# A change to a kernel

A Trainium2 kernel in raw Bass. Each change is traced through the code before it is run; then its result is given, and at the end why.

## The inputs

From the reference program:

~~~python
D_MODEL = 1024
BATCH = 1
SEQ = 512
DEPTH = 2
D_MIX = D_MODEL
W_CONV = D_MIX // 4
W_GLA = D_MIX // 4
W_MLA = D_MIX // 4
W_CFM = D_MIX // 4
SC_WIDTH = 3
GLA_HEADS = 4
GLA_DV = W_GLA // GLA_HEADS
GLA_DK = GLA_DV // 2
GLA_LOWRANK = 16
GLA_TAU = 16.0
GLA_CHUNK = 64
MLA_HEADS = 4
MLA_V_DIM = W_MLA // MLA_HEADS
MLA_NOPE = 64
MLA_ROPE = 32
MLA_Q_RANK = 256
MLA_KV_RANK = 128
ROPE_BASE = 10000.0
Q_BLOCK = 128
CFM_WIDTH = 31
D_FF = 2816
FFN_CONV_WIDTH = 3
DN_ALPHA = (2.0 * DEPTH) ** 0.25
DN_BETA = (8.0 * DEPTH) ** -0.25
EPS = 1e-5
SPLIT_SIZES = (
    W_CONV, W_CONV, W_CONV,
    GLA_HEADS * GLA_DK, GLA_HEADS * GLA_DK, W_GLA, W_GLA,
    GLA_LOWRANK, GLA_LOWRANK,
    MLA_Q_RANK, MLA_KV_RANK, MLA_ROPE,
    2 * W_CFM,
)
D_IN = sum(SPLIT_SIZES)
DEPTH_2 = 1
CTX_LEN = 256
GRID_W = 64
MIX_W = 2 * D_MODEL
SSD_HEADDIM = 64
SSD_W = 3 * MIX_W // 4
SSD_HEADS = SSD_W // SSD_HEADDIM
SSD_GROUPS = 4
SSD_HPG = SSD_HEADS // SSD_GROUPS
SSD_STATE = 128
def setup_inputs(seed=0):
    out = dict(first_inputs(seed))
    for name, value in second_inputs(seed + 1).items():
        if name != "x":
            out[name + "_2"] = value
    return out
def setup_inputs(seed=0):
    import zlib
    import numpy as np
    out = dict(_drawn_inputs(seed))
    spreads = {}
    factors = {'b_gla_a': 8.0,
     'g_gla_head': 6.704,
     'g_mla_q': 6.305,
     'g_mla_kv': 4.272,
     'g_cfm_ln': 5.17,
     'b_cfm_ln': 4.92,
     'g_branch': 3.417,
     'ctx_2': 7.158,
     'c_ctx_2': 8.0,
     'b_mod_2': 2.88,
     'norm1_w_2': 5.312,
     'norm2_w_2': 3.384,
     'conv_b_2': 21.996,
     'd_skip_2': 35.232,
     'ssd_norm_w_2': 6.205,
     'pool_scale_2': 2.799,
     'router_b_2': 6.975,
     'b1_2': 24.877,
     'b2_2': 64.0,
     'final_norm_w_2': 8.148}
    for name, (base, spread) in spreads.items():
        noise = np.random.default_rng([zlib.crc32(name.encode()), seed]).standard_normal(out[name].shape)
        drawn = base * np.exp(spread * noise) if base else spread * noise
        out[name] = jnp.asarray(drawn.astype(out[name].dtype))
    for name, factor in factors.items():
        out[name] = (out[name] * factor).astype(out[name].dtype)
    return out
~~~

## The kernel

This version passes the check below. Parts that the changes do not touch are left out, as marked.

~~~python
from contextlib import ExitStack
import numpy as np
import concourse.bass as bass
from concourse import mybir
P = 128
T = 512
TB = T // P
D = 1024
KD = D // P
DEPTH = 2
D_FF = 2816
KF = D_FF // P
# ... lines 13 to 15 left out
NOPE = 64
ROPE = 32
# ... lines 18 to 32 left out
SSD_HEADS = GROUPS * HPG
HEAD_W = 64
SSD_W = SSD_HEADS * HEAD_W
GW = HPG * HEAD_W
XC = SSD_W // P
# ... lines 38 to 56 left out
TWO_PI = 2.0 * np.pi
# ... lines 58 to 69 left out
BLOCK2_COLS = [("cond", 16), ("b_mod", 48), ("norm1_w", 8), ("norm2_w", 8), ("final_w", 8),
               ("conv_w", SSD_TAPS * (XC + 2 * GROUPS)), ("conv_b", XC + 2 * GROUPS), ("ssd_norm_w", XC), ("pool_scale", 4)]
ROWS = [("dt_bias", DT_W), ("a_log", DT_W), ("d_skip", SSD_HEADS), ("router_b", EXPERTS)]
CONST_COLS = [("ident", P), ("ones", P), ("ones_d", P), ("ones_mix", P), ("heads64", P), ("upto", P), ("after", P),
              ("inv_freq", 1), ("eps", 1), ("sin_sign", 1), ("eps2", 1), ("before", P), ("from", P), ("pool_share", len(POOL_WINDOWS) * GRID_W)]
# ... lines 75 to 98 left out
    def up(self, *names):
        self.n += 1
        for name in names:
            self.note(*name)
        return 1
# ... lines 104 to 107 left out
def build(nc, io, marks, found):
    with ExitStack() as ctx:
# ... lines 110 to 113 left out
        pe_done, act_done, dve_done = sem("pe_done"), sem("act_done"), sem("dve_done")
        moe_pe_done, moe_act_done, moe_dve_done = sem("moe_pe_done"), sem("moe_act_done"), sem("moe_dve_done")
# ... lines 116 to 137 left out
        bank_pairs = [ctx.enter_context(nc.psum_tensor(f"bank{i}", [P, 1024], F32)) for i in range(4)]
# ... lines 139 to 160 left out
        def const(name):
            a, n = CONST_AT[name]
            return consts[:, a:a + n]
# ... lines 164 to 222 left out
        xtok = rows(TB, SSD_W)
        btok = rows(TB, GROUPS * P)
        y_start = place[0]
        xctx = rows(CB, SSD_W)
        bctx = rows(CB, GROUPS * P)
        place[0] = y_start
        ytok = rows(TB, SSD_W)
        states = rows(2, SSD_W)
        xw_at = place[0]
        xw, xs = region(SSD_W), region(SSD_W)
# ... lines 233 to 236 left out
        dt_raw, dt, la, cs, ecs, etot = (rows(NB, DT_W) for _ in range(6))
        wdec = dt_raw
        yoffs = [a[:, i, 0:GW] for a in (turn_tables, rstd) for i in range(2)]
        rs_tok = sb("rs_tok", [P, TB])
        probe = sb("probe", [P, 1])
# ... lines 242 to 249 left out
        sumsq = sb("sumsq", [P, TB])
        mixed = work[:, 0:(XC + 4) * T].rearrange("p (c t) -> p c t", t=T)
# ... lines 252 to 307 left out
        def when(*name):
            return marks[name][1] if marks is not None else 1
# ... lines 310 to 320 left out
        def bank_of(*name):
            return banks[marks[("bank",) + name][1] if marks is not None else 0]
        @block.sync
        def _(sp):
# ... lines 325 to 373 left out
        def _(pool):
# ... lines 375 to 389 left out
            pool.wait_ge(pe_done, when("full", "yt", XC - 1))
# ... lines 391 to 400 left out
            for half in range(2):
                r = slice(half * 32, half * 32 + 32)
                nc.gpsimd.tensor_copy(two_idents[r, :], const("ident")[r, r]).then_inc(pool_done, did.up())
            pool.wait_ge(pool_done, did.n)
            pool.wait_ge(pe_done, when("full", "out2", KD - 1))
# ... lines 406 to 421 left out
            def block_of(i, ahead):
                e = pool.value_load(table[0:1, 0, bass.ds(i + ahead, 1)], min_val=0, max_val=EXPERTS - 1)
                return e, pool.value_load(table[0:1, 1, bass.ds(i + ahead, 1)], min_val=0, max_val=TB - 1)
# ... lines 425 to 476 left out
        def _(pe):
            did = Count("pe", found)
            state = {"job": 0, "tile": 0, "pending": 0, "stream": 0, "mod": 0}
            holder = [None] * 8
            def bank(*name):
                b = state["job"] % 8
                state["job"] += 1
                if holder[b] is not None:
                    pe.wait_ge(*reached("free", *holder[b]))
                holder[b] = name
                found[("bank",) + name] = ("bank", b)
                return banks[b]
            def mm(out, l, r, start, stop, *full):
                ins = nc.tensor.matmul(out, l, r, start=start, stop=stop)
                if full:
                    ins.then_inc(pe_done, did.up(("full",) + full))
                elif state["pending"]:
                    ins.then_inc(s_used, state["pending"])
                    state["pending"] = 0
            def loaded(index):
                n = state["tile"]
                state["tile"] += 1
# ... lines 499 to 501 left out
            def tile():
                if state["stream"] == MOD_AT:
                    state["stream"] += 6 * KD
                state["stream"] += 1
                return loaded(state["stream"] - 1)
            def modulation(part):
                out = bank("mod", part)
                first, n = MOD_PARTS[part]
                assert state["mod"] == first
                pe.wait_ge(act_done, when("csil"))
                for m in range(n):
                    w = loaded(MOD_AT + first + m).rearrange("p (k m) -> p k m", m=P)
                    for k in range(KD):
                        mm(out[:, 2 * m:2 * m + 2], w[:, k, :], csil[:, 2 * k:2 * k + 2], k == 0, k == KD - 1,
                           *(("mod", part) if (m, k) == (n - 1, KD - 1) else ()))
                    used()
                state["mod"] += n
            def used(n=1):
                state["pending"] += n
            def chunks(name, lhs, rhs, n, m=P, width=T, ready=None):
                out = bank(*name)
                for k in range(n):
                    if ready:
                        pe.wait_ge(*reached(*ready, k))
                    mm(out[0:m, 0:width], lhs(k), rhs(k), k == 0, k == n - 1, *(name if k == n - 1 else ()))
            def norm(tag, src, at, n, ones, center=True, width=T):
                if center and tag[0] == "in":
                    out = bank("mean", tag)
                    for k in range(n):
                        pe.wait_ge(s_x[k // 2], 16)
                        mm(out[:], ones, src[:, k, :], k == 0, k == n - 1, *(("mean", tag) if k == n - 1 else ()))
                if center and tag[0] == "cfm":
                    pe.wait_ge(dve_done, when("norm_in", tag))
                    chunks(("mean", tag), lambda k: ones, lambda k: src[:, k, :], n)
                if ("mean", tag) in MOD_PARTS:
                    modulation(("mean", tag))
                chunks(("var", tag), lambda k: ones, lambda k: squares(width)[:, at + k, :], n, width=width,
# ... lines 539 to 541 left out
            def running(kind, tag, src, k, ready):
                if k == 0:
                    state[kind] = bank(kind, tag)
                pe.wait_ge(*reached(*ready, k))
                mm(state[kind][:], ones_d, src[:, k, :], k == 0, k == KD - 1, *((kind, tag) if k == KD - 1 else ()))
# ... lines 547 to 553 left out
            def token_values(l, first):
                if first == 0:
                    state["gv"] = [loaded(in_layer + GV_TILE + i).rearrange("p (k m) -> p k m", m=MIX) for i in range(2)]
                w0, w1 = state["gv"]
                for b in range(first, first + 2):
                    out = bank("gv", l, b)
                    for k in range(KD):
                        mm(out[:, 0:MIX], hT[:, k, b * P:(b + 1) * P], (w0 if k < 4 else w1)[:, k % 4, :],
# ... lines 562 to 565 left out
            ident, ones, ones_mix, ones_d = const("ident"), const("ones"), const("ones_mix"), const("ones_d")
            norm(("in",), xT, 0, KD, ones_d)
            for l in range(DEPTH):
                in_layer = state["stream"]
# ... lines 570 to 572 left out
                norm(("kv", l), sq, 0, 1, ones, center=False)
# ... lines 574 to 576 left out
                state["stream"] = in_layer + len(PROJ) + 2
# ... lines 578 to 583 left out
                for b in range(TB):
                    mm(bank("mv", l, b)[:, 0:MIX], ckv[:, b * P:(b + 1) * P], wkv[:, MIX:2 * MIX], True, True,
# ... lines 586 to 598 left out
                def values(name, vals, probs_of, h):
                    o = DV * (h % 2)
                    out = bank(*name)
                    for s in range(TB):
                        mm(out[o:o + DV, :], vals[:, s, h * DV:(h + 1) * DV], probs_of(s), s == 0, s == TB - 1,
# ... lines 604 to 609 left out
                for i in range(HEADS * TB):
# ... lines 611 to 615 left out
                    out = bank("turn", l, i)
# ... lines 617 to 628 left out
                for j in range(TB):
                    for d in range(2):
                        pe.wait_ge(dve_done, when("kdec", l, j, d))
                        out = bank("gdiag", l, j, d)
                        for i in range(NSUB):
                            mm(out[:, i * 64:(i + 1) * 64], kdec[:, d, i, :], qdiag[:, d, j, i * 64:(i + 1) * 64],
# ... lines 635 to 642 left out
                    for h in range(HEADS):
                        out = bank("goff", l, j, h)
                        hp = slice(DK * h, DK * (h + 1))
                        if j > 0:
                            mm(out[:, 0:j * P], khat[hp, 1, j % 2, :], qhat[hp, 1, j % 2, 0:j * P], True, True,
                               *(("goff", l, j, h) if j == TB - 1 else ()))
                        if j < TB - 1:
                            mm(out[:, (j + 1) * P:T], khat[hp, 0, j % 2, :], qhat[hp, 0, j % 2, (j + 1) * P:T],
# ... lines 651 to 658 left out
                for h in range(HEADS):
                    values(("yb", l, h), vtok, lambda s: amat(h)[:, s, :], h)
                    if h >= 2:
                        norm(("gla", l, h - 2), sq, h - 2, 1, const("heads64"), center=False)
                def mix_part(w, out, m, ks):
                    for k in ks:
                        mm(out[:], w[:, k, :], yn[:, k, :], k == 0, k == 3, *(("mix", l, m) if k == 3 else ()))
                opened = [(tile().rearrange("p (k m) -> p k m", m=P), bank("mix", l, m)) for m in range(MIX_OPEN)]
# ... lines 667 to 675 left out
                for m in range(KD):
                    if m < MIX_OPEN:
                        mix_part(*opened[m], m, (2, 3))
                    else:
                        w = tile().rearrange("p (k m) -> p k m", m=P)
                        mix_part(w, bank("mix", l, m), m, (0, 1, 4, 5, 6, 7, 2, 3))
# ... lines 682 to 686 left out
                first = state["stream"]
                def split_tile(t):
                    kind, a, b = FFN_SEQ[t]
                    found[("split", l, t)] = ("tile", state["tile"])
# ... lines 691 to 693 left out
                def three(out, hi, lo, x_hi, x_lo, at, k, start, stop, *full):
                    w = slice(at * P, (at + 1) * P)
                    mm(out[:], hi[:, w], x_hi[:, k, :], start, False)
                    mm(out[:], lo[:, w], x_hi[:, k, :], False, False)
                    mm(out[:], hi[:, w], x_lo[:, k, :], False, stop, *full)
                def first_pair():
                    (hi0, lo0), (hi1, lo1) = split_tile(0), split_tile(1)
                    outs = [bank("up", l, 0, v) for v in range(2)]
                    for v, hi in enumerate((hi0, hi1)):
                        for k in range(KD):
                            if v == 0:
                                pe.wait_ge(act_done, when("h_hi", l, k))
                            mm(outs[v][:], hi[:, k * P:(k + 1) * P], h_hi[:, k, :], k == 0, False)
                    for v, lo in enumerate((lo0, lo1)):
                        pe.wait_ge(dve_done, when("w_lo", l, v))
                        for k in range(KD):
                            mm(outs[v][:], lo[:, k * P:(k + 1) * P], h_hi[:, k, :], False, False)
                    for v, hi in enumerate((hi0, hi1)):
                        for k in range(KD):
                            if v == 0:
                                pe.wait_ge(dve_done, when("h_lo", l, k))
                            mm(outs[v][:], hi[:, k * P:(k + 1) * P], h_lo[:, k, :], False, k == KD - 1,
# ... lines 716 to 718 left out
                def up(t, c, v):
                    hi, lo = split_tile(t)
                    pe.wait_ge(dve_done, when("w_lo", l, t))
                    out = bank("up", l, c, v)
                    for k in range(KD):
                        three(out, hi, lo, h_hi, h_lo, k, k, k == 0, k == KD - 1,
                              *(("up", l, c, v) if k == KD - 1 else ()))
                    did.note("split_used", l, t)
                    used()
                def down(t, p, m):
                    hi, lo = split_tile(t)
                    pe.wait_ge(dve_done, when("w_lo", l, t))
                    out = bank("down", l, p, m)
# ... lines 732 to 752 left out
                state["stream"] = first + 2 * KF + 3 * KD
                running("mean", ("ln2", l), xT, KD - 1, ("norm_in", ("ln2", l)))
                if l == DEPTH - 1:
                    state["job"] += 1
                norm(("ln2", l), xT, 0, KD, ones_d)
            assert state["mod"] == 6 * KD
            for k in range(KD):
                running("var", ("x1",), sq, k, ("square", ("x1",)))
            def turn(c):
                for kind, n, src in (("x", TB, conv_x[:, c % 2] if c < XC else b_t[:, c - XC]),
                                     ("c", CB, conv_c[:, c % 2])):
                    pe.wait_ge(act_done, when("conv_out", kind, c))
                    out = bank("tok", kind, c)
# ... lines 766 to 774 left out
            for c in range(XC + 2 * GROUPS):
                w = tile().rearrange("p (k m) -> p k m", m=P)
                chunks(("chan", "x", c), lambda k: w[:, k, :], lambda k: xT[:, k, :], KD)
                if 1 <= c <= XC + GROUPS:
                    turn(c - 1)
                if c < XC + GROUPS:
                    chunks(("chan", "c", c), lambda k: w[:, k, :], lambda k: hc[:, k, :], KD, width=CTX)
                used()
                if c == 0:
                    pe.wait_ge(act_done, when("dt_kept"))
                    out = bank("dt")
                    for b in range(NB):
                        mm(out[:, b * DT_W:(b + 1) * DT_W], dt_t[:, b * P:(b + 1) * P], ident[0:DT_W, 0:DT_W],
                           True, True, *(("dt",) if b == NB - 1 else ()))
            after_conv = state["stream"]
            z_tiles = 4 * (SSD_W // 512)
# ... lines 791 to 794 left out
            def gate_projection(cg, b):
                out = bank("z", cg, b)
                for k in range(KD):
                    if b == 0 and k % 2 == 0:
                        state["z", k // 2] = loaded(after_conv + 4 * cg + k // 2).rearrange("p (k n) -> p k n", n=512)
                    mm(out[:], xT[:, k, b * P:(b + 1) * P], state["z", k // 2][:, k % 2, :], k == 0, k == KD - 1,
# ... lines 801 to 805 left out
            out = bank("cs")
            for b in range(NB):
                for d, tri in enumerate((const("upto"), const("from"))):
                    a = b * DT_W + d * SSD_HEADS
                    mm(out[:, a:a + SSD_HEADS], tri, la[:, b, d * SSD_HEADS:(d + 1) * SSD_HEADS], True, True,
                       *(("cs",) if (b, d) == (NB - 1, 1) else ()))
            mm(bank("total")[:, 0:NB * DT_W], ones, la.rearrange("p b n -> p (b n)"), True, True, "total")
# ... lines 813 to 816 left out
            pe.wait_ge(act_done, when("conv_out", "x", XC + 2 * GROUPS - 1))
            for s, (d, kind, b) in enumerate(SCAN):
                if kind == "c" and s in POOL_BEFORE:
                    pool_projection(POOL_BEFORE[s])
                if kind == "x":
                    c_of = lambda g: c_t[:, g, b * P:(b + 1) * P]
                    out = bank("cb", s)
                    for g in range(GROUPS):
                        mm(out[:, g * P:(g + 1) * P], b_t[:, g, b * P:(b + 1) * P], c_of(g), True, True,
                           *(("cb", s) if g == GROUPS - 1 else ()))
                    if s in POOL_BEFORE:
                        pool_projection(POOL_BEFORE[s])
                    gate_projection(*divmod(s - 2 * CB, TB))
                    def segments(g):
                        pe.wait_ge(dve_done, when("seg_in", s, g))
                        for half in range(2):
                            mm(bank("seg", s, g, half)[:, 0:GW], const(("after", "before")[d]),
                               seg_in[:, g % 2, half * GW:(half + 1) * GW], True, True, "seg", s, g, half)
                    def within(g):
                        pe.wait_ge(dve_done, when("amat2", s, g))
                        out = bank("yd", s, g)
                        for e in range(HPG):
                            o = e * HEAD_W
                            mm(out[:, o:o + HEAD_W], seg[:, g % 2, e * P:(e + 1) * P], xs[:, g * GW + o:g * GW + o + HEAD_W],
                               True, True, *(("yd", s, g) if e == HPG - 1 else ()))
                    segments(0)
                    for g in range(GROUPS):
                        if g == 0:
                            pe.wait_ge(dve_done, when("state", SCAN_PREV[s]))
                        mm(bank("yoff", s, g)[:, 0:GW], c_of(g), states[:, d, g * GW:(g + 1) * GW], True, True,
                           "yoff", s, g)
                    pe.wait_ge(dve_done, when("xs", s))
                    for g in range(GROUPS):
                        if g + 1 < GROUPS:
                            segments(g + 1)
                        within(g)
                pe.wait_ge(dve_done, when("xw", s))
                for g in range(GROUPS):
                    src = (btok if kind == "x" else bctx)[:, b, g * P:(g + 1) * P]
                    mm(bank("st", s, g)[:, 0:GW], src, xw[:, g * GW:(g + 1) * GW], True, True, "st", s, g)
            for i in range(Z_BESIDE, SSD_W // 512 * TB):
                gate_projection(*divmod(i, TB))
            w = loaded(after_conv + z_tiles + 4)
            for g in range(4):
                pe.wait_ge(dve_done, when("pooled", g))
# ... lines 862 to 888 stand in the diff
            used()
            pe.wait_ge(dve_done, when("logits_t"))
            out = bank("logits")
            for b in range(TB):
                mm(out[:, b * EXPERTS:(b + 1) * EXPERTS], logits_t[:, b * P:(b + 1) * P], ident[0:EXPERTS, 0:EXPERTS],
                   True, True, *(("logits",) if b == TB - 1 else ()))
            for b in range(TB):
                for half in range(2):
                    out = bank("h2t", b, half)
                    for k in range(4):
                        ins = nc.tensor.transpose(out[:, k * P:(k + 1) * P],
                                                  xT[:, half * 4 + k, b * P:(b + 1) * P], ident)
                    ins.then_inc(pe_done, did.up(("full", "h2t", b, half)))
            pe.wait_ge(dve_done, when("chosen"))
            out = bank("rank")
            for b in range(TB + 1):
                for c in range(min(b + 1, TB)):
                    mm(out[:, b * EXPERTS:(b + 1) * EXPERTS], const("before") if c == b else ones, chosen[:, c, :],
                       c == 0, c == min(b, TB - 1), *(("rank",) if (b, c) == (TB, TB - 1) else ()))
            assert state["stream"] == io["wstream"].shape[0] - PAD_TILES
            for b in range(8):
                if holder[b] is not None:
                    pe.wait_ge(*reached("free", *holder[b]))
                    holder[b] = None
            assert state["pending"] == 0
            def meta_of_slots():
                for b in range(TB):
                    ins = nc.tensor.matmul(banks[7][:, 0:4], pick[:, b, :], picks_e[:, b, :], start=b == 0,
                                           stop=b == TB - 1)
                return ins
            def x_turned(half):
                out = banks[(6, 0)[half]]
                for k in range(4):
                    ins = nc.tensor.transpose(out[:, k * P:(k + 1) * P],
                                              block_rows[:, (half * 4 + k) * P:(half * 4 + k + 1) * P], ident)
                return ins
            def first_x_of_slots(half):
                out = banks[(6, 0)[half]]
                for k in range(4):
                    c = half * 4 + k
                    for b in range(TB):
                        ins = nc.tensor.matmul(out[:, k * P:(k + 1) * P], h2[:, b, c * P:(c + 1) * P],
                                               pick_first[:, b, :].bitcast(F32), start=b == 0, stop=b == TB - 1)
                ins.then_inc(pe_done, did.up(("first_x_t", half)))
            pe.wait_ge(dve_done, when("first_pick"))
# ... lines 934 to 949 left out
            def expert_block(i, more):
                turn_did = Count("pe", found, ("moe" if more else "moe_last",))
                def bias(out, at):
# ... lines 953 to 972 left out
                bias(banks[0:2], 0)
# ... lines 974 to 978 left out
                bias(banks[2:4], D)
# ... lines 980 to 984 left out
                bias(banks[4:6], 2 * D).then_inc(moe_pe_done, turn_did.up(("y_bias",)))
# ... lines 986 to 1007 left out
            for m in range(KD):
                out = bank("sums", m)
                if m % 4 == 0:
                    pe.wait_ge(moe_act_done, in_turn(last, "y_kept", m // 4, more=False))
                mm(out[:], y_slot[:, m * P:(m + 1) * P], last_rows, True, False)
                if m == 0:
                    pe.wait_ge(s_sum, 16 * TB)
                for b in range(TB):
                    mm(out[:, b * P:(b + 1) * P], h2[:, b, m * P:(m + 1) * P], ident, False, b == TB - 1,
# ... lines 1017 to 1022 left out
        def _(act):
            did = Count("act", found)
            norms = []
            def deviation(tag, eps="eps", width=T, scale=1.0, out=None):
                if out is None:
# ... lines 1028 to 1030 left out
                    norms.append(tag)
                nc.scalar.activation(probe[0:1, :], const("ones")[0:1, 0:1], ACT.Sqrt).then_inc(act_done, did.up())
                act.wait_ge(pe_done, when("full", "var", tag))
                act.wait_ge(act_done, did.n)
                nc.scalar.activation(out, bank_of("var", tag)[:, 0:width], ACT.Sqrt, bias=const(eps),
                    scale=scale).then_inc(act_done, did.up(("free", "var", tag), ("deviation", tag)))
# ... lines 1037 to 1043 left out
            def shifted(tag, src, dst, n, bcol, func=ACT.Identity):
                act.wait_ge(act_done, did.n)
                for k in range(n):
                    act.wait_ge(dve_done, when("normed", tag, k))
                    nc.scalar.activation(dst[:, k, :], src[:, k, :], func, bias=bcol(k)).then_inc(act_done,
# ... lines 1049 to 1059 left out
            for l in range(DEPTH):
# ... lines 1061 to 1074 left out
                deviation(("kv", l), scale=1.0 / P)
# ... lines 1076 to 1087 left out
                scale = (NOPE + ROPE) ** -0.5
# ... lines 1089 to 1107 left out
                keep("q", scale=DK ** -0.5)
                for i in range(HEADS * TB):
# ... lines 1110 to 1113 left out
                    nc.scalar.activation(score[:, i % 2, :], bank_of("score", l, i)[:], ACT.Copy,
                        scale=scale).then_inc(act_done, did.up(("free", "score", l, i), ("score_kept", l, i)))
                    act.wait_ge(dve_done, when("negmax", l, i))
                    act.wait_ge(act_done, did.n)
                    nc.scalar.activation(probs[:, i % 2, :], score[:, i % 2, :], ACT.Exp, bias=negmax[:, i:i + 1],
# ... lines 1119 to 1123 left out
                    if i == DECAY_STEP + 1:
                        for d in range(2):
                            act.wait_ge(dve_done, when("la_abs", l, d))
                            nc.scalar.activation(e_la[:, d, :], e_la[:, d, :], ACT.Exp, scale=-1.0).then_inc(act_done,
                                did.up())
                        for d in range(2):
                            act.wait_ge(act_done, did.all_but(1))
                            nc.scalar.activation(e_la[:, d, :], e_la[:, d, :], ACT.Ln, bias=const("ones")[:,
# ... lines 1132 to 1138 left out
                for j in range(TB):
                    for d in range(2):
                        act.wait_ge(dve_done, when("kdec_arg", l, j, d))
                        nc.scalar.activation(kdec[:, d], kdec[:, d], ACT.Exp, scale=-1.0).then_inc(act_done,
                            did.up(("kdec_exp", l, j, d)))
                    for d in range(2):
                        if 0 < (TB - 1 - j, j)[d]:
# ... lines 1146 to 1150 left out
                            nc.scalar.activation(khat[:, d, j % 2, :], cpos[:, d, j * P:(j + 1) * P], ACT.Exp,
                                bias=cpos[:, d, a:a + 1], scale=-1.0).then_inc(act_done, did.up())
                            act.wait_ge(act_done, did.n)
                            nc.scalar.activation(qhat[:, d, j % 2, t0:t1], cpos[:, d, t0:t1], ACT.Exp, bias=cneg[:,
# ... lines 1155 to 1214 left out
                for k in range(KD):
                    act.wait_ge(dve_done, when("normed", ("ln1", l), k))
                    nc.scalar.activation(h_hi[:, k, :], xT[:, k, :], ACT.Identity, bias=col(l, "ln1_b", k)).then_inc(
# ... lines 1218 to 1231 left out
                for t, (kind, c, v) in enumerate(FFN_SEQ):
                    if 1 <= t < len(FFN_SEQ) - 2:
                        round_tile_ff(t + 2)
                    if l == DEPTH - 1 and (kind, c) == ("down", FFN_PARTS - 1):
# ... lines 1236 to 1241 left out
                        if v == CTX_VAR + 1:
                            deviation(("ctx1",), "eps2", CTX)
# ... lines 1244 to 1262 left out
            for k in range(KD):
                act.wait_ge(dve_done, when("normed", ("ln2", DEPTH - 1), k))
                nc.scalar.activation(hT[:, k, :], xT[:, k, :], ACT.Identity, bias=col(DEPTH - 1, "ln2_b", k)).then_inc(
# ... lines 1266 to 1270 left out
            deviation(("x1",), "eps2")
# ... lines 1272 to 1277 left out
            def convolved_x(c):
                dst = conv_x[:, c % 2] if c < XC else (b_t[:, c - XC] if c < XC + GROUPS else c_t[:, c - XC - GROUPS])
                act.wait_ge(dve_done, when("conv", "x", c))
                act.wait_ge(act_done, did.n)
                nc.scalar.activation(dst, conv_x[:, c % 2], ACT.Silu, bias=col2("conv_b", c)).then_inc(act_done,
                    did.up(("conv_out", "x", c)))
            def convolved_c(c):
                act.wait_ge(dve_done, when("conv", "c", c))
                act.wait_ge(act_done, did.n)
                nc.scalar.activation(conv_c[:, c % 2], conv_c[:, c % 2], ACT.Silu, bias=col2("conv_b",
                    c)).then_inc(act_done, did.up(("conv_out", "c", c)))
            def to_tokens(c):
                for kind, n, xd, bd in (("x", TB, xtok, btok), ("c", CB, xctx, bctx)):
                    dst, o = (xd, c * P) if c < XC else (bd, (c - XC) * P)
# ... lines 1292 to 1304 left out
            for c in range(XC + 2 * GROUPS):
                keep_channels("x", pad_x, T, c)
                if c < XC + GROUPS:
                    keep_channels("c", pad_c, CTX, c)
                convolved_x(c)
                if 1 <= c <= XC + GROUPS:
                    to_tokens(c - 1)
                if c < XC + GROUPS:
# ... lines 1313 to 1315 left out
            nc.scalar.activation(dt[:], dt[:], ACT.Exp, scale=-1.0).then_inc(act_done, did.up())
            act.wait_ge(act_done, did.n)
            nc.scalar.activation(dt[:], dt[:], ACT.Ln, bias=const("ones")[:, 0:1]).then_inc(act_done,
# ... lines 1319 to 1321 left out
            def pool_out(g):
                act.wait_ge(pe_done, when("full", "pool", g))
                act.wait_ge(dve_done, when("conv", "x", XC + 2 * GROUPS - 1))
# ... lines 1325 to 1337 left out
            act.wait_ge(act_done, did.n)
            nc.scalar.activation(flat(etot), bank_of("total")[:, 0:NB * DT_W], ACT.Exp).then_inc(act_done,
                did.up(("exps2",)))
            act.wait_ge(dve_done, when("wdec_arg"))
            act.wait_ge(act_done, did.n)
            nc.scalar.activation(wdec[:], wdec[:], ACT.Exp).then_inc(act_done, did.up(("wdec_exp",)))
            pool_out(1)
            for s, (d, kind, b) in enumerate(SCAN):
                if s in POOL_BEFORE:
                    pool_out(POOL_BEFORE[s])
                if kind == "x":
                    i = s - 2 * CB
                    act.wait_ge(s_res, 16)
                    act.wait_ge(pe_done, when("full", "z", *divmod(i, TB)))
                    act.wait_ge(act_done, did.n)
                    nc.scalar.activation(hT[:, i, :], bank_of("z", *divmod(i, TB))[:], ACT.Copy).then_inc(act_done,
                        did.up(("free", "z") + divmod(i, TB)))
                    for g in range(GROUPS):
                        if g >= 2:
                            act.wait_ge(pe_done, when("full", "yd", s, g - 2))
                        elif SCAN_BEFORE_X[s] is not None:
                            act.wait_ge(pe_done, when("full", "yd", SCAN_BEFORE_X[s], g + 2))
                        for half in range(2):
                            act.wait_ge(pe_done, when("full", "seg", s, g, half))
                            act.wait_ge(act_done, did.n)
                            nc.scalar.activation(seg[:, g % 2, half * GW:(half + 1) * GW], bank_of("seg", s, g,
                                half)[:, 0:GW], ACT.Exp).then_inc(act_done, did.up(("free", "seg", s, g, half),
                                ("seg_exp", s, g)))
            for i in range(Z_BESIDE):
                act.wait_ge(act_done, did.n)
                nc.scalar.activation(hT[:, i, :], hT[:, i, :], ACT.Silu).then_inc(act_done, did.up(("z_silu", i)))
            act.wait_ge(dve_done, when("pool_pads"))
            for g in range(4):
                if g >= 2:
                    act.wait_ge(dve_done, when("pooled", g - 2))
                act.wait_ge(act_done, did.n)
                nc.scalar.activation(pool_in[:, g % 2, :, POOL_PAD:POOL_PAD + GRID_W], pool_raw[g].rearrange("p (r t) -> p r t", t=GRID_W), ACT.Copy).then_inc(act_done, did.up(("pool_kept", g)))
            def row_squares(b):
                act.wait_ge(dve_done, when("gated", Z_BESIDE + b))
                act.wait_ge(act_done, did.n)
                nc.scalar.activation(sq[:, 0:3, :].rearrange("p k t -> p (k t)"), ytok[:, b, :], ACT.Square,
                    accum_out=sumsq[:, b:b + 1]).then_inc(act_done, did.up())
            for i in range(Z_BESIDE, SSD_W // 512 * TB):
                act.wait_ge(dve_done, when("gated", i - 2) if i >= Z_BESIDE + 2 else when("scan_done"))
                act.wait_ge(pe_done, when("full", "z", *divmod(i, TB)))
# ... lines 1383 to 1399 stand in the diff
                nc.scalar.activation(mixed[:, c, :], bank_of("yt", c)[:], ACT.Copy, scale=col2("ssd_norm_w",
                    c)).then_inc(act_done, did.up(("free", "yt", c), ("mixed", c)))
            act.wait_ge(s_bias, 64)
            act.wait_ge(dve_done, when("biases_cleared"))
            nc.scalar.activation(biases[0:64, :], biases_raw[0:64, :], ACT.Copy).then_inc(act_done, did.up(("biases_hi",)))
            for k in range(KD):
                act.wait_ge(dve_done, when("mixer_out", k))
                nc.scalar.activation(sq[:, k, :], hT[:, k, :], ACT.Square).then_inc(act_done, did.up(("square",
                    ("x2",), k)))
            deviation(("x2",), "eps2")
            shifted(("x2",), xT, xT, KD, lambda k: modv[:, 3 * KD + k, 0:1])
            for b in range(TB):
                if b == TB // 2:
                    act.wait_ge(dve_done, when("logits_less_max"))
                    act.wait_ge(act_done, did.n)
                    nc.scalar.activation(gate, gate, ACT.Exp).then_inc(act_done, did.up(("gate_exp",)))
                for half in range(2):
                    act.wait_ge(pe_done, when("full", "h2t", b, half))
                    act.wait_ge(act_done, did.n)
                    nc.scalar.activation(h2[:, b, half * 512:(half + 1) * 512], bank_of("h2t", b, half),
                        ACT.Copy).then_inc(act_done, did.up(("h2_row", b, half), ("free", "h2t", b, half)))
            n_tiles = io["wstream"].shape[0]
            by_slot = lambda b: banks[b].rearrange("p (k s) -> p k s", s=P)
            def round_tile(i, t):
                act.wait_ge(s_tile[t % RING], i * (16 * MOE_TILES // RING) + 16 * (n_tiles // RING + t // RING + 1))
                if t >= SPLITS:
                    act.wait_ge(s_freed, i * MOE_TILES + (t + 1 - SPLITS))
                nc.scalar.activation(w_hi[t % SPLITS], ring[:, t % RING, :], ACT.Copy).then_inc(s_hi, 1)
            act.wait_ge(pe_done, when("full", "h2t", TB - 1, 1))
            act.wait_ge(dve_done, when("normed_all", ("x2",)))
            for t in range(SPLITS):
                act.wait_ge(s_tile[t % RING], 16 * (n_tiles // RING + t // RING + 1))
                nc.scalar.activation(w_hi[t % SPLITS], ring[:, t % RING, :], ACT.Copy).then_inc(s_hi, 1)
            for half in range(2):
                act.wait_ge(pe_done, when("first_x_t", half))
                nc.scalar.activation(xg_hi[:, 4 * half:4 * half + 4, :], by_slot((6, 0)[half]),
                    ACT.Copy).then_inc(act_done, did.up(("first_xg_hi", half)))
            act.wait_ge(pe_done, when("first_meta"))
            nc.scalar.activation(meta, banks[7][:, 0:4], ACT.Copy).then_inc(act_done, did.up(("first_meta_kept",)))
            act.wait_ge(dve_done, when("table"))
            act.wait_ge(pool_done, when("first_route"))
            def expert_block(i, more):
                turn_did = Count("act", found, ("moe" if more else "moe_last",))
                def sigmoid(half):
                    act.wait_ge(moe_dve_done, in_turn(i, "g_part", half, more=more))
                    nc.scalar.activation(sig, g_part, ACT.Sigmoid, scale=SWIGLU_ALPHA).then_inc(moe_act_done,
# ... lines 1446 to 1476 left out
                for n in range(2):
                    nc.scalar.activation(y_slot[:, n * 512:(n + 1) * 512], banks[4 + n], ACT.Copy,
                        scale=gate_cur).then_inc(moe_act_done, turn_did.up(("y_kept", n)))
# ... lines 1480 to 1489 left out
            deviation(("final",), "eps2")
        @block.vector
        def _(dve):
# ... lines 1493 to 1501 left out
            def inverse(tag, width=T, out=None):
                if out is None:
                    out = rstd[:, len(norms) % 2, 0:width]
                    norms.append(tag)
# ... lines 1506 to 1556 left out
            nc.vector.tensor_scalar(ang, ang, const("inv_freq")[q, :], None, ALU.mult).then_inc(dve_done, did.up())
# ... lines 1558 to 1587 left out
            nc.vector.tensor_scalar(sin_t[q, :], sin_t[q, :], const("sin_sign")[q, :], None,
                ALU.mult).then_inc(dve_done, did.up())
            for l in range(DEPTH):
# ... lines 1591 to 1640 left out
                one = const("ones")[:, 0:1]
# ... lines 1642 to 1724 left out
                for j in range(TB):
# ... lines 1726 to 1758 left out
                    for d, mask in enumerate((const("upto"), const("after"))):
# ... lines 1760 to 1899 left out
            def convolve(c):
                if c >= 2:
                    if c - 2 < XC + GROUPS:
                        dve.wait_ge(pe_done, when("full", "tok", "x", c - 2))
                    dve.wait_ge(act_done, when("conv_out", "x", c - 2))
                for kind, pad, dst, width in [("x", pad_x, conv_x, T), ("c", pad_c, conv_c, CTX)]:
                    if kind == "c" and c >= XC + GROUPS:
# ... lines 1907 to 1919 left out
            for c in range(XC + 2 * GROUPS):
# ... lines 1921 to 1942 left out
            dve.wait_ge(act_done, when("tokens", "c", XC + GROUPS - 1))
            for s, (d, kind, b) in enumerate(SCAN):
# ... lines 1945 to 1960 left out
                else:
                    mask = const(("upto", "from")[d])
# ... lines 1963 to 2026 left out
                for g in range(GROUPS):
# ... lines 2028 to 2030 left out
                    if first:
                        dve.wait_ge(dve_done, did.n)
                        nc.vector.tensor_copy(st, src).then_inc(dve_done, did.up(("free", "st", s, g), ("state", s)))
                    else:
                        dve.wait_ge(dve_done, did.n)
                        nc.vector.tensor_tensor(st, st, src, ALU.add).then_inc(dve_done, did.up(("free", "st", s, g),
                            ("state", s)))
# ... lines 2038 to 2047 left out
            def pool_window(g):
# ... lines 2049 to 2063 left out
                share = const("pool_share")[:, g * GRID_W:(g + 1) * GRID_W].unsqueeze(1).to_broadcast([P, GRID_ROWS, GRID_W])
# ... lines 2065 to 2078 left out
            dve.wait_ge(act_done, when("tok_dev"))
            nc.vector.reciprocal(rs_tok[:], rs_tok[:]).then_inc(dve_done, did.up())
            for b in range(TB):
                dve.wait_ge(dve_done, did.n)
                nc.vector.tensor_scalar(ytok[:, b, :], ytok[:, b, :], rs_tok[:, b:b + 1], None,
                    ALU.mult).then_inc(dve_done, did.up(("ynormed", b)))
            dve.wait_ge(pe_done, when("full", "yt", XC - 1))
            nc.vector.memset(biases.bitcast(F32), 0.0).then_inc(dve_done, did.up(("biases_cleared",)))
            for m in range(KD):
# ... lines 2088 to 2093 left out
                dve.wait_ge(pe_done, when("full", "out2", m))
                dve.wait_ge(dve_done, did.n)
                nc.vector.scalar_tensor_tensor(out=hT[:, m, :], in0=bank_of("out2", m)[:], scalar=modv[:, 2 * KD + m,
                    0:1], in1=hT[:, m, :], op0=ALU.mult, op1=ALU.add).then_inc(dve_done, did.up(("free", "out2", m),
                    ("mixer_out", m)))
            rms_scaled(("x2",), xT, hT, lambda k: gains[:, 2, k:k + 1])
            dve.wait_ge(pe_done, when("full", "out2", KD - 1))
# ... lines 2101 to 2159 left out
            one = const("ones")[:, 0:1]
# ... lines 2161 to 2240 left out
                        ALU.subtract).then_inc(moe_dve_done, turn_did.up(("act_lo", half)))
                for t in range(SPLITS, KD + SPLITS - 1):
                    rest_of_tile(i, t)
                swiglu(0)
                for t in range(KD + SPLITS - 1, KD + SPLITS + 2):
                    rest_of_tile(i, t)
                rest_of_act(0)
                for t in range(KD + SPLITS + 2, 2 * KD + SPLITS - 1):
                    rest_of_tile(i, t)
                swiglu(1)
                for t in range(2 * KD + SPLITS - 1, 2 * KD + SPLITS + 1):
                    rest_of_tile(i, t)
                rest_of_act(1)
                rest_of_tile(i, 2 * KD + SPLITS + 1)
                if more:
                    for half in range(2):
                        c = slice(4 * half, 4 * half + 4)
                        dve.wait_ge(moe_act_done, in_turn(i, "xg_hi", half, more=more))
                        nc.vector.tensor_tensor(xg_lo[:, c, :], by_slot((6, 0)[half]), xg_hi[:, c, :].bitcast(F32),
                            ALU.subtract).then_inc(moe_dve_done, turn_did.up(("xg_kept", half)))
                    for t in range(MOE_TILES, MOE_TILES + SPLITS):
                        rest_of_tile(i, t)
                    dve.wait_ge(moe_dve_done, own_turn(i, turn_did))
                    turn_did.close()
            last = blocks_but_last(dve)
            with dve.Fori(0, last) as i:
                expert_block(i, True)
            expert_block(last, False)
            dve.wait_ge(moe_pool_done, in_turn(last, "gate_cur", more=False))
            nc.vector.tensor_scalar(last_rows, iota, row_next, None, ALU.is_equal).then_inc(dve_done,
                did.up(("last_rows",)))
            for m in range(KD):
                dve.wait_ge(pe_done, when("full", "sums", m))
                nc.vector.scalar_tensor_tensor(out=hT[:, m, :], in0=bank_of("sums", m), scalar=modv[:, 5 * KD + m, 0:1],
                    in1=hT[:, m, :], op0=ALU.mult, op1=ALU.add).then_inc(dve_done, did.up(("summed", m),
                    ("free", "sums", m)))
            rms_scaled(("final",), xT, hT, lambda k: col2("final_w", k))
MOD_AT = DEPTH * (len(PROJ) + 4 + KD + 2 * KF + -(-KF // 8) * KD)
MOD_PARTS = {}
FFN_PARTS = -(-KF // 8)
FFN_SEQ = []
for _p in range(FFN_PARTS):
    _cs = range(8 * _p + (_p > 0), min(8 * _p + 9, KF))
    FFN_SEQ += [("up", _c, _v) for _c in _cs for _v in range(2)]
# ... lines 2285 to 2290 stand in the diff
        spots += [(("gla", l), 2)]
        spots += [(("var", ("ln1", l)), 2)] + [(("ff", l, t), 1) for t in MOD_BEHIND] + [(("var", ("ln2", l)), 2)]
    first = 0
    for part, n in spots:
        MOD_PARTS[part] = (first, n)
        first += n
    assert first == 6 * KD, first
_mod_parts()
SCAN = [(0, "c", 0), (1, "c", 1), (0, "c", 1), (1, "c", 0)]
for _b in range(TB):
    SCAN += [(0, "x", _b), (1, "x", TB - 1 - _b)]
Z_BESIDE = 8
POOL_BEFORE = {2: 2, 2 * CB: 3}
CTX_VAR = 3
PAD_TILES = 5
SCAN_PREV = {s: s - 2 for s in range(2, len(SCAN))}
SCAN_BEFORE_X = {s: s - 1 if s > 2 * CB else None for s in range(2 * CB, len(SCAN))}
def _parts():
    out, left = [], TWO_PI
    for bits in (10, 11, 24):
        e = np.floor(np.log2(left))
        unit = 2.0 ** (e + 1 - bits)
        part = np.floor(left / unit) * unit if bits < 24 else float(np.float32(left))
        out.append(float(part))
        left -= part
    return out
TWO_PI_PARTS = _parts()
PI_BELOW = 3.1415925
BOUND = 1e30
def _cols(a):
    return np.ascontiguousarray(a.reshape(-1, P).T)
def _taps(w):
    k, c = w.shape
    return w.reshape(k, c // P, P).transpose(2, 1, 0).reshape(P, -1)
def _tiles(w):
    k, m = w.shape[0] // P, w.shape[1] // P
    full = -(-k // 8) * 8
    out = np.zeros((m, full // 8, P, 8, P), w.dtype)
    v = w.reshape(k, P, m, P).transpose(2, 0, 1, 3)
    for i in range(k):
        out[:, i // 8, :, i % 8, :] = v[:, i]
    return out.reshape(m * (full // 8), P, TILE)
def layer_tiles(inp, l):
    w = inp["w_in"][l]
# ... lines 2335 to 2345 left out
    out.append(gv)
# ... lines 2347 to 2350 left out
    up = np.zeros((P, 512), w.dtype)
# ... lines 2352 to 2355 left out
    out.append(np.stack([ff[:KF], ff[KF:]], 1).reshape(2 * KF, P, TILE))
    out.append(_tiles(inp["w_ffn_down"][l]))
    return out
def constants():
    f = np.float32
    t = np.arange(P)
    out = {"ident": np.eye(P), "ones": np.ones((P, P)), "ones_d": np.full((P, P), 1 / D),
           "ones_mix": np.full((P, P), 1 / MIX),
           "heads64": (t[:, None] // 64 == t[None] // 64) / 64, "upto": t[:, None] <= t[None],
           "after": t[:, None] > t[None], "eps2": np.full((P, 1), EPS2), "before": t[:, None] < t[None],
# ... lines 2366 to 2370 left out
    for w in POOL_WINDOWS:
        s = np.arange(GRID_W)
        share.append(f(1) / (np.clip(s + w - w // 2, 0, GRID_W) - np.clip(s - w // 2, 0, GRID_W)).astype(f))
    out["pool_share"] = np.tile(np.concatenate(share), (P, 1))
    return np.concatenate([out[n].astype(f) for n, _ in CONST_COLS], 1)
# ... lines 2376 to 2383 left out
def layout(inputs):
# ... lines 2385 to 2398 left out
    tiles.append(np.zeros((-n % RING, P, TILE), np.float32))
# ... lines 2400 to 2406 left out
def kernel(**inputs):
# ... lines 2408 to 2418 left out
    nc, _ = program(program(None)[1])
# ... lines 2420 to 2422 left out
~~~

## The check

Each version is built for the chip and then run in the instruction-level simulator with its race detector on. The run must end, and the outputs must be finite and agree with the reference within bounds. A version can fail by a data race, a semaphore race, a deadlock, NaN or inf, wrong values, a read of memory that it has not written, or a refusal by the build. The simulator fills memory that was never written with NaN and refuses most reads of bytes that still belong to an earlier tile.

## Change 1, to the kernel above

~~~diff
--- before.py
+++ after.py
@@ -862,27 +862,39 @@
                 mm(bank("poolw", g)[:], w[:, g * P:(g + 1) * P], pooled[:, g, :], True, True, "poolw", g)
             used()
             state["stream"] = after_conv + z_tiles + 5
+            ahead, begun = [], []
+            for m in range(OUT_AHEAD):
+                ahead += [tile().rearrange("p (k m) -> p k m", m=P) for _ in range(2)]
+                begun.append(bank("out2", m))
+                for k in range(XC, XC + 4):
+                    if m == 0:
+                        pe.wait_ge(act_done, when("mixed", k))
+                    mm(begun[m][:], ahead[2 * m + 1][:, k % 8, :], mixed[:, k, :], k == XC, False)
             for b in range(TB):
                 pe.wait_ge(dve_done, when("ynormed", b))
             for c in range(XC):
+                if c == 8 - OUT_AHEAD:
+                    state["job"] += OUT_AHEAD
                 out = bank("yt", c)
                 for b in range(TB):
                     ins = nc.tensor.transpose(out[:, b * P:(b + 1) * P], ytok[:, b, c * P:(c + 1) * P], ident)
                 ins.then_inc(pe_done, did.up(("full", "yt", c)))
             for m in range(KD):
-                out = bank("out2", m)
-                for k in range(XC + 4):
+                out = begun[m] if m < OUT_AHEAD else bank("out2", m)
+                left = XC if m < OUT_AHEAD else XC + 4
+                for k in range(left):
                     if k % 8 == 0:
-                        w = tile().rearrange("p (k m) -> p k m", m=P)
+                        w = ahead[2 * m + k // 8] if m < OUT_AHEAD else tile().rearrange("p (k m) -> p k m", m=P)
                     if m == 0:
                         pe.wait_ge(act_done, when("mixed", k))
-                    mm(out[:], w[:, k % 8, :], mixed[:, k, :], k == 0, k == XC + 3,
-                       *(("out2", m) if k == XC + 3 else ()))
-                    if k % 8 == 7:
+                    mm(out[:], w[:, k % 8, :], mixed[:, k, :], k == 0 and m >= OUT_AHEAD, k == left - 1,
+                       *(("out2", m) if k == left - 1 else ()))
+                    if k in (7, left - 1):
                         used()
                 if m > 0:
                     running("var", ("x2",), sq, m - 1, ("square", ("x2",)))
             running("var", ("x2",), sq, KD - 1, ("square", ("x2",)))
+            state["job"] += 8 - OUT_AHEAD
             w = tile().rearrange("p (k m) -> p k m", m=P)
             chunks(("router",), lambda k: w[:, k, 0:EXPERTS], lambda k: xT[:, k, :], KD, EXPERTS,
                    ready=("norm_out", ("x2",)))
@@ -1383,17 +1395,19 @@
                 act.wait_ge(act_done, did.n)
                 nc.scalar.activation(zs[:, i % 2, :], bank_of("z", *divmod(i, TB))[:], ACT.Silu).then_inc(act_done,
                     did.up(("free", "z") + divmod(i, TB), ("z_silu", i)))
+                if i == SSD_W // 512 * TB - 1:
+                    nc.scalar.activation(probe[0:1, :], const("ones")[0:1, 0:1], ACT.Sqrt).then_inc(act_done, did.up())
                 if i > Z_BESIDE:
                     row_squares(i - 1 - Z_BESIDE)
-            row_squares(TB - 1)
-            act.wait_ge(act_done, did.n)
-            nc.scalar.activation(rs_tok[:], sumsq[:], ACT.Sqrt, bias=const("eps2"),
-                scale=1.0 / SSD_W).then_inc(act_done, did.up(("tok_dev",)))
             for g in range(4):
                 act.wait_ge(pe_done, when("full", "poolw", g))
                 act.wait_ge(act_done, did.n)
                 nc.scalar.activation(mixed[:, XC + g, :], bank_of("poolw", g)[:], ACT.Copy, scale=col2("pool_scale",
                     g)).then_inc(act_done, did.up(("free", "poolw", g), ("mixed", XC + g)))
+            row_squares(TB - 1)
+            act.wait_ge(act_done, did.n)
+            nc.scalar.activation(rs_tok[:], sumsq[:], ACT.Sqrt, bias=const("eps2"),
+                scale=1.0 / SSD_W).then_inc(act_done, did.up(("tok_dev",)))
             for c in range(XC):
                 act.wait_ge(pe_done, when("full", "yt", c))
                 act.wait_ge(act_done, did.n)
@@ -2285,6 +2299,7 @@
     FFN_SEQ += [("down", _p, _m) for _m in range(KD)]
 MOD_BEHIND = tuple(range(2, 56, 3))
 MIX_OPEN = 6
+OUT_AHEAD = 2
 def _mod_parts():
     spots = []
     for l in range(DEPTH):
~~~

### Trace

1. The diff, in order.
- PE: four `tile()` calls, `bank("out2", 0)` and `bank("out2", 1)`, and eight matmuls on `mixed[:, 12..15, :]` move ahead of the `ynormed` waits.
- PE: the yt loop adds 2 to `state["job"]` at c == 6.
- PE: out2 loop: m < 2 runs k = 0..11 on the opened banks, with changed start, stop, completion and `used()`.
- PE: `state["job"] += 6` precedes the router.
- ACT: a `Sqrt` into `probe` at i == 11; `row_squares(3)` and the `rs_tok` Sqrt move behind the four pool copies into `mixed[:, 12 + g, :]`.
- Module: `OUT_AHEAD = 2`.

2. Banks. SSD_W = 24 × 64 = 1536, so XC = 12. Let poolw 0 be job J (relative bank 0). The four gate projections i = 8..11 are J-4..J-1, relative 4..7; poolw takes 0..3. New: out2 0 and 1 are J+4 and J+5, relative 4 and 5, after `free` of z 8 and z 9, which ACT posts with `z_silu`. yt 0..5 are J+6..J+11: 6, 7, 0, 1, 2, 3. At c = 6 the job moves from J+12 to J+14, so yt 6..11 take 6, 7, 0, 1, 2, 3 and miss the open banks 4 and 5.

3. What follows? At m = 1 `running(... m - 1 ...)` opens var x2 at J+20, relative 4, held by out2 0. The wait on its `free` needs DVE after full out2 0, already issued by PE. out2 2 is J+21, relative 5, held by out2 1, whose twelfth matmul is issued before. out2 3..7 are J+22..J+26: 6, 7, 0, 1, 2. var remains alone in 4. Job 27 + 6 = 33, relative 1, for the router. Before the change: yt J+4..J+15, out2 0, 1 and var J+16..J+18, the rest through J+24, router J+25, relative 1. The residues match, so fixed uses such as `banks[7]` and `(6, 0)[half]` see the same rotation.

4. Accumulation. For m = 0: k = 12 has start True, 13..15 False, stop False; later k = 0 evaluates `k == 0 and m >= OUT_AHEAD` = False, and k = 11 stops and posts out2 0. The Trainium skill's PSUM page says first_mm clears bits in its own 2 KiB bank only; step 2 shows no other matmul or transpose touches banks 4 and 5 between, so the sums survive. The sixteen k are each taken once. For m ≥ 2, left = 16 with start at k = 0. Nothing is lost in the sum.

5. Weights. `ahead` holds m0 tile 0, m0 tile 1, m1 tile 0, m1 tile 1: the stream order. The early part reads `ahead[2 * m + 1][:, k % 8, :]`, slots 4..7 for k = 12..15; the late part reads `ahead[2 * m + k // 8]`, slots 0..7 then 0..3. Each agrees with the old `w[:, k % 8, :]`. `used()` falls at k = 7 and 11 for m < 2, and at 7 and 15 for the rest: sixteen releases for sixteen tiles. A pending release rides on the next non-full matmul; the TensorE page states that matmuls complete in program order, so release follows the reads.

6. Can the tile waits hang? The poolw matmuls are all full ones, so they post no `s_used`; the pool tile and whatever the last gate projection left pending go out at the first early matmul. If all four z tiles are pending, 4 + 1 plus the two tiles loaded for m = 0 makes 7 unreleased slots; formerly 4 + 1 + 1 = 6. After that matmul at most 4 are held. `RING` and the gate release lines are left out. Printed bounds: `opened` holds 6 tiles together, and the pad of 5 (`-n % RING`) needs RING ≥ 6. A ring of 6 would leave the six open mix tiles no prefetch; that suggests more slots but proves nothing. This stays a modest risk.

7. Waits between engines. The early matmuls wait `mixed` 12..15 at m = 0. ACT now makes these right after the gate loop, each after full poolw g, and before row_squares(3). poolw needs only `pooled`, which PE awaited in the same place before. ACT at i = 11 waits gated 10 through row_squares(2), which needs nothing from the early matmuls. Then row_squares(3) → tok_dev → DVE ynormed → PE yt → ACT mixed 0..11 → PE k = 0..11. Had ACT kept the old order this would still advance; in the new order no cycle appears either. At m = 0 the late loop waits mixed 0..11 one by one, and m ≥ 1 inherits all sixteen.

8. Does the earlier write of `mixed[:, 12 + g]` reach bytes still in use? `mixed` is work columns 0..8191; the four parts are 6144..8191. Previously row_squares(3) put gated 11 before them; now only gated 10 and poolw g do. Candidates are btok, ytok and zs. The btok reads are the `st` matmuls, ahead of poolw on in-order PE. ytok was already being scaled by DVE after tok_dev while the old code wrote these parts, and PE reads all of ytok for yt 11 while mixed 4 is written, so a clash there would be a race in the code that passes. If the regions start at column 0, xtok (6144) and btok (2048) fill 0..8191 exactly and ytok starts at 8192. zs lies in left-out lines; its first write waits `scan_done`, which suggests a scan region past ytok, but this is not printed. No printed line makes it overlap.

9. Added Sqrt on ACT. It writes `probe[0:1, :]` from the constant ones. Its neighbour, row_squares(2), waits `act_done` at `did.n`, and the pool copies wait it too, so the next probe write in deviation x2 is ordered. Its count enters through `did.up()`, and marks are remeasured by the first program pass. Operands are SBUF, legal for ACT.

10. Moved row_squares(3). It waits gated 11 and its own earlier activations, writes sumsq column 3 and the scratch `sq[:, 0:3]`; rs_tok then waits `did.n`, so all four columns are written. `square x2` overwrites sq later, after `mixer_out`, and var x2 reads only that. The `biases_cleared` memset and the gpsimd copies still follow full yt 11; the new PE reads touch the ring and mixed, which the out2 loop also read after that point.

11. Weighing. Banks, accumulation flags, weight slots, releases and waits close. The riskiest new access is the open sum in relative banks 4 and 5 across twelve transposes, closed by `state["job"] += OUT_AHEAD` at c == 6. What stays open is the ring depth (a hang) and the zs placement (a race), both in left-out lines, with indirect hints on the safe side. The forecast is a pass.

Verdict before the run: it passes the check (chance of passing: 78 in 100).

### Result

The version passed the check.

## Why change 1 passed

A near version failed with a data race:

~~~text
PsumBankConflict: PSUM bank conflict (core 0): PE WRITE(bank2) and the earlier Activation READ(bank2) both use PSUM bank 5, partitions 0-31, and nothing orders them: the earlier instruction is Activation instruction #2096 and engine PE is only synchronized with Activation instructions through #2095.
Prior Instruction I-13211 : ACT Activation out=[dt.float32@sb_work_set+18064:[[26016, 128], [1, 512]]] in=[dt.float32@bank2_set+512:[[1024, 128], [1, 512]], 0, dt.float32@sb_work_set+20793:[[26016, 128], [1, 1]], 0] func=ActivationFunctionType.Copy  update:S[moe_act_done]++1
[cut]
~~~

From that version to this one:

~~~diff
--- before.py
+++ after.py
@@ -895,4 +895,5 @@
                     running("var", ("x2",), sq, m - 1, ("square", ("x2",)))
             running("var", ("x2",), sq, KD - 1, ("square", ("x2",)))
+            state["job"] += 8 - OUT_AHEAD
             w = tile().rearrange("p (k m) -> p k m", m=P)
             chunks(("router",), lambda k: w[:, k, 0:EXPERTS], lambda k: xT[:, k, :], KD, EXPERTS,
~~~

The change takes the bank numbers out of step most easily after its own hunk. `bank` hands out `state["job"] % 8`. Counting from poolw 0 as job 0, the old code reached the router at job 25. The new order takes out2 at 4 and 5, yt at 6 to 11, skips two, takes yt at 14 to 19, var at 20 and out2 2 to 7 at 21 to 26. The router would be job 27. `state["job"] += 8 - OUT_AHEAD` adds 6, giving 33, and 33 and 25 are both 1 mod 8, so every later bank is the old one.

Without that line all later banks move by two. The router is then followed by fixed uses such as `banks[4 + n]`, read by ACT for `y_kept`. `holder` has been cleared there, so `bank("sums", m)` brings no `free` wait for m = 0 to 6. Of ACT's work, PE waits only `y_kept` 0 for the sums matmuls of m = 0 to 2; behind them `running` waits `square` final 0, which ACT issues after `y_kept` 1, and m = 4 waits `y_kept` 1.

The message shows an ACT Copy of bank 5 counted on `moe_act_done`, which fits `y_kept` 1, with PE synchronized one instruction short. The PE write is likely the sums matmul at m = 1; it is not named. The rule that unordered engines may not share a bank and quadrant is in the message and in the Trainium skill's PSUM page.

On a chip. No chip run of this version is shown, and a pass in the simulator leaves that open.

The trace in hindsight. The forecast was right. Step 3 decided it: its count, 27 + 6 = 33 against the old router at 25, both relative bank 1, recounts correctly. It tied the match to `banks[7]` and `(6, 0)[half]`, but not to `banks[4 + n]` with the `y_kept` wait per four sums, where the near version broke. Step 11 named the skip at c == 6 as the closing line, which guards another risk. No step's conclusion is false, but two details are: step 8 says that PE reads all of `ytok` for yt 11, which reads only one 128-column strip of each of the four blocks, and step 11's twelve transposes are twelve yt banks of four transposes each. Steps 6 and 8 rested on left-out lines for the ring depth and the place of `zs`; the pass settles that neither stops the run or races in the simulator.

To carry over. When a change takes or skips entries of a rotating bank counter, count the residue at the end of the edit and follow it to later code that names banks by number or waits by position, above all where the rotation's own `free` waits have been cleared.
